# A change to a kernel

A Trainium2 kernel in raw Bass. Each change is traced through the code before it is run; then its result is given, and at the end why.

## The inputs

From the reference program:

~~~python
D_MODEL = 1024
BATCH = 1
SEQ = 512
DEPTH = 1
N_MIXERS = 2
EPS = 1e-6
DSW_PATTERNS = ((128, 1), (512, 4), (2048, 16))
DSW_GROUPS = len(DSW_PATTERNS)
DSW_HEADS = 16
DSW_HEAD_DIM = D_MODEL // DSW_HEADS
DSW_IN_DIM = 3 * DSW_GROUPS * DSW_HEADS * DSW_HEAD_DIM
GLA_HEADS = 4
GLA_DK = D_MODEL // 2
GLA_DV = D_MODEL
GLA_HK = GLA_DK // GLA_HEADS
GLA_HV = GLA_DV // GLA_HEADS
GLA_GATE_RANK = 16
GLA_TAU = 16.0
GLA_CHUNK = 64
GLA_SPLITS = (GLA_DK, 2 * GLA_DK, 2 * GLA_DK + GLA_DV, 2 * GLA_DK + GLA_DV + GLA_GATE_RANK)
GLA_IN_DIM = 2 * GLA_DK + 2 * GLA_DV + GLA_GATE_RANK
FFN_DIM = 2816
CONV_WIDTH = 3
N_ATTN_LAYERS = (DEPTH + 1) // N_MIXERS
N_GLA_LAYERS = DEPTH // N_MIXERS
kernel_name = "hybrid_dilated_attn_gla_convffn_adaln"
_drawn_inputs = setup_inputs
def setup_inputs(seed: int = 0) -> dict:
    key = jax.random.key(seed)
    ks = jax.random.split(key, 20)
    D, F = D_MODEL, FFN_DIM
    def nrm(k, shape, scale):
        return jax.random.normal(k, shape, jnp.float32) * scale
    return {
        "x": nrm(ks[0], (BATCH, SEQ, D), 1.0),
        "c": nrm(ks[1], (BATCH, D), 1.0),
        "w_ada": nrm(ks[2], (DEPTH, D, 6 * D), 0.5 * D ** -0.5),
        "b_ada": nrm(ks[3], (DEPTH, 6 * D), 0.01),
        "norm_mix": 1.0 + nrm(ks[4], (DEPTH, D), 0.01),
        "norm_ffn": 1.0 + nrm(ks[5], (DEPTH, D), 0.01),
        "attn_w_in": nrm(ks[6], (N_ATTN_LAYERS, D, DSW_IN_DIM), D ** -0.5),
        "attn_w_out": nrm(ks[7], (N_ATTN_LAYERS, D, D), D ** -0.5),
        "gla_w_in": nrm(ks[8], (N_GLA_LAYERS, D, GLA_IN_DIM), D ** -0.5),
        "gla_w_gate": nrm(ks[9], (N_GLA_LAYERS, GLA_GATE_RANK, GLA_DK), GLA_GATE_RANK ** -0.5),
        "gla_b_gate": nrm(ks[10], (N_GLA_LAYERS, GLA_DK), 0.01),
        "gla_norm": 1.0 + nrm(ks[11], (N_GLA_LAYERS, GLA_HV), 0.01),
        "gla_w_out": nrm(ks[12], (N_GLA_LAYERS, GLA_DV, D), GLA_DV ** -0.5),
        "ffn_w_up": nrm(ks[13], (DEPTH, D, 2 * F), D ** -0.5),
        "ffn_conv_w": nrm(ks[14], (DEPTH, CONV_WIDTH, F), CONV_WIDTH ** -0.5),
        "ffn_conv_b": nrm(ks[15], (DEPTH, F), 0.01),
        "ffn_w_down": nrm(ks[16], (DEPTH, F, D), F ** -0.5),
        "norm_final": 1.0 + nrm(ks[17], (D,), 0.01),
    }
def setup_inputs(seed=0):
    import zlib
    import numpy as np
    out = dict(_drawn_inputs(seed))
    spreads = {}
    factors = {'b_ada': 6.331, 'norm_mix': 8.0, 'norm_ffn': 8.0, 'ffn_conv_b': 8.0, 'norm_final': 5.746}
    for name, (base, spread) in spreads.items():
        noise = np.random.default_rng([zlib.crc32(name.encode()), seed]).standard_normal(out[name].shape)
        drawn = base * np.exp(spread * noise) if base else spread * noise
        out[name] = __import__('jax').numpy.asarray(drawn.astype(out[name].dtype))
    for name, factor in factors.items():
        out[name] = (out[name] * factor).astype(out[name].dtype)
    return out
~~~

## The kernel

This version passes the check below. Parts that the changes do not touch are left out, as marked.

~~~python
from contextlib import ExitStack
import concourse.bass as bass
from concourse import mybir
F32 = mybir.dt.float32
F32R = mybir.dt.float32r
ACT = mybir.ActivationFunctionType
ALU = mybir.AluOpType
AX = mybir.AxisListType
P = 128
T = 512
D = 1024
KT = D // P
NT = T // P
H, E = 16, 64
PAIRS = H // 2
GROUPS = 3
FF = 2816
FT = FF // P
HALF = T // 2
QUAD = 32
EPS = 1e-6
SCORE_SCALE = float(E) ** -0.5
MASKED = -3.0e38
ROOT_STEPS = 6
MIX_STEPS = 8
STRIPS = 3 * GROUPS
RING = 3
# ... lines 28 to 37 stand in the diff
ROWS_B = 4 * FT
def strip_of(s):
    if s < GROUPS:
        return "v", s
    return "qk"[(s - GROUPS) % 2], (s - GROUPS) // 2
# ... lines 43 to 49 left out
def decoder_layer(nc, x, c, w_ada, b_ada, norm_mix, norm_ffn, attn_w_in, attn_w_out,
# ... lines 51 to 55 left out
    w_qkv = attn_w_in[0].rearrange("(t p) n -> p t n", p=P)
# ... lines 57 to 60 left out
    with ctx:
        def tensor(scope, name, shape, dt=F32):
            return scope.enter_context(nc.sbuf_tensor(name, shape, dt))
        def sem(name):
            return ctx.enter_context(nc.semaphore(name))
        xT = tensor(ctx, "xT", [P, KT, T])
        raw = tensor(ctx, "raw", [P, RING, KT, P])
        wh = tensor(ctx, "wh", [P, FRING, KT, P], F32R)
        wl = tensor(ctx, "wl", [P, FRING, KT, P], F32R)
        ident = tensor(ctx, "ident", [P, P])
        ones = tensor(ctx, "ones", [P, P])
        mask = tensor(ctx, "mask", [P, 2, HALF])
        cols_a = tensor(ctx, "cols_a", [P, ROWS_A])
        cols_b = tensor(ctx, "cols_b", [P, ROWS_B])
        mod_raw = tensor(ctx, "mod_raw", [P, MOD])
        mod = tensor(ctx, "mod", [P, MOD])
        gain = tensor(ctx, "gain", [P, 2, KT])
        cond = tensor(ctx, "cond", [P, 5, KT])
# ... lines 79 to 84 left out
        root = tensor(ctx, "root", [P, ROOT_STEPS + 1, 3 * NT])
# ... lines 86 to 97 left out
        ol = tensor(scope_a, "ol", [P, PAIRS, T], F32R)
        hh = tensor(scope_a, "hh", [P, KT, T], F32R)
        hl = tensor(scope_a, "hl", [P, KT, T], F32R)
# ... lines 101 to 113 stand in the diff
        scope_f = ExitStack()
        sq2 = tensor(scope_f, "sq2", [P, 2, T])
        sq_sum = tensor(scope_f, "sq_sum", [P, T])
# ... lines 117 to 131 left out
        scope_e = ExitStack()
        out_n = tensor(scope_e, "out_n", [P, NT, D])
        nfin = tensor(scope_e, "nfin", [P, D])
# ... lines 135 to 140 stand in the diff
        ada1_in = [sem(f"ada1_in{i}") for i in range(len(ADA1) * KT // 2)]
        raw_in = [sem(f"raw_in{i}") for i in range(RING)]
# ... lines 143 to 161 stand in the diff
        tail_done = sem("tail_done")
        acc_step = sem("acc_step")
        y_done = sem("y_done")
# ... lines 165 to 185 left out
        TURN_V_AT = {3: 0, 5: 1, 7: 2}
        ADA_READ_AT = {0: 0, 1: 1, 2: 2, 3: 3, 5: 4, 6: 5, 7: 6, 8: 7}
        ADA_AT = 10
# ... lines 189 to 195 stand in the diff
        OUT_AHEAD = 4
        out_banks = banks[0:OUT_AHEAD]
# ... lines 198 to 214 stand in the diff
            return isinstance(n, int) and n == 0
        def is_last(n):
            return isinstance(n, int) and n == PAIRS - 1
        def qkv_bank(n, par, s):
            return banks[s] if is_first(n) and s in (2, 3) else proj[(par + s) % 2]
        def qkv_slot(n, s):
            return RING if is_first(n) and s == RING else s % RING
        def split_at(n, h):
# ... lines 223 to 236 stand in the diff
            return slice(at, at + n) if isinstance(at, int) else bass.ds(at, n)
        def bodies(eng, body):
            body(0, 0, True, False)
# ... lines 240 to 244 left out
        def p_blocks(j):
            tiles = (2 * (j % 2), 2 * (j % 2) + 1)
            return [(b, part) for b in tiles for part in range(2) if not (j == 0 and b == 0 and part == 0)]
        def tile_of(t, f):
            at = slice(f, f + 1) if isinstance(f, int) else bass.ds(f, 1)
# ... lines 250 to 288 left out
        def _(sp):
            sp.dma_start(cond[:, 0, :], c_cols).then_inc(c_in, 16)
            for i in range(NT):
                sp.dma_start(x_nat[:, i, :], x_rows[i]).then_inc(x_in[i], 16)
            ada1_src = ada[:, :, 0:MOD1 * P].rearrange("p t (g n) -> p t g n", g=2)
# ... lines 294 to 319 stand in the diff
                    ada_loads = (4, 7) if first else (2, 5)
                    if s in ada_loads:
                        half = ada_loads.index(s)
# ... lines 323 to 336 stand in the diff
                load_strips(n, False)
            for o in range(OUT_STRIPS):
                g = QKV_STRIPS + o
                sp.wait_ge(h_ready, g - RING + 1)
                sp.wait_ge(l_ready, g - RING + 1)
                sp.dma_start(raw[:, g % RING], w_o[:, :, P * o:P * (o + 1)]).then_inc(raw_in[g % RING], 16)
            def up_columns(f, u):
                return w_up[:, :, columns(sp, FF * u + P * f, P)]
            for j in range(FRAW):
                sp.wait_ge(h_ready, QKV_STRIPS + OUT_STRIPS - 1 + j)
                sp.wait_ge(l_ready, QKV_STRIPS + OUT_STRIPS - 1 + j)
                sp.dma_start(raw[:, j], up_columns(0, j)).then_inc(fraw_in[j], 16)
            with sp.Fori(1, FT) as f:
                for u in range(2):
# ... lines 351 to 353 left out
                    sp.dma_start(raw[:, u], src).then_inc(fraw_in[u], 16)
            with sp.Fori(0, FT // 2) as m:
                for u in range(2):
# ... lines 357 to 360 left out
                    sp.dma_start(raw[:, u].rearrange("p t n -> p (t n)"), src).then_inc(fraw_in[u], 16)
# ... lines 362 to 365 left out
                for m, done, value in ((i + NT, out_done, i + 1), (i, (out_pool_done, out_a_done)[i // 2], i % 2 + 1)):
                    sp.wait_ge(done, value)
                    sp.dma_start(out_rows[i][:, T * (m // 4):T * (m // 4 + 1)], out_part(out_n, m)).then_inc(stored, 16)
# ... lines 369 to 374 stand in the diff
            nc.gpsimd.memset(same[:], 0.0).then_inc(const_done, 1)
            pool.wait_ge(const_done, 4)
            nc.gpsimd.affine_select(out=ident[:], in_=ident[:], compare_op=ALU.not_equal, fill=1.0, base=0,
                                    pattern=[[-1, P]], channel_multiplier=1).then_inc(const_done, 1)
            view = same[:].rearrange("p (a i) -> p a i", i=4)
            nc.gpsimd.affine_select(out=view, in_=view, compare_op=ALU.not_equal, fill=1.0, base=0,
                                    pattern=[[0, P // 4], [-1, 4]], channel_multiplier=1).then_inc(const_done, 1)
            pool.wait_ge(const_done, 6)
            for r in range(4):
                if r:
                    pool.wait_ge(const_done, 6 + 2 * r)
                part = mask[QUAD * r:QUAD * (r + 1), 0]
                nc.gpsimd.affine_select(out=part[:, 0:P], in_=part[:, 0:P], compare_op=ALU.is_ge, fill=MASKED,
                                        base=-r, pattern=[[1, P]], channel_multiplier=-4).then_inc(const_done, 1)
                nc.gpsimd.affine_select(out=part[:, P:HALF], in_=part[:, P:HALF], compare_op=ALU.is_ge, fill=MASKED,
                                        base=r, pattern=[[-1, P]], channel_multiplier=4).then_inc(const_done, 1)
            pool.wait_ge(const_done, 14)
            for g in range(2):
# ... lines 393 to 413 stand in the diff
                    pool.wait_ge(shifted, (KT * hf + t) // 2 + 1)
                    nc.gpsimd.tensor_tensor(fl[:, t, tokens], xs2[:, t // 2 % 2], fh[:, t, tokens].bitcast(F32),
                                            ALU.subtract).then_inc(low_done[0], 1)
            pool.wait_ge(gained, 2)
            pool.wait_ge(rstd_step, 3)
            for i in (0, 1):
                nc.gpsimd.tensor_scalar(out_part(out_n, i), out_part(out_n, i),
                                        root[:, ROOT_STEPS, 2 * NT + i:2 * NT + i + 1], 0.0, ALU.mult, ALU.add
                                        ).then_inc(out_pool_done, 1)
        @block.tensor
        def _(pe):
            pe.wait_ge(const_done, 16)
            for i in range(NT):
                pe.wait_ge(x_in[i], 16)
            for t in range(KT):
                if t >= 4:
                    pe.wait_ge(start_taken, t - 3)
                for i in range(NT):
                    last = nc.tensor.transpose(banks[t % 4][:, P * i:P * (i + 1)], x_nat[:, i, P * t:P * (t + 1)], ident[:])
                last.then_inc(start_turned, 1)
# ... lines 434 to 479 stand in the diff
                    nc.tensor.matmul(bank[:], wh[:, slot, t], xh[:, t], start=False, stop=False)
                    last = nc.tensor.matmul(bank[:], wh[:, slot, t], xl[:, t], start=False, stop=(t == KT - 1))
                return last
            def make_scores(n, par, d):
                if d == 0:
                    pe.wait_ge(strip_taken, STRIPS * n)
                pe.wait_ge(masked, 4 * (n - 1) + d + 1)
                side, tiles = d // 2, (2 * (d % 2), 2 * (d % 2) + 1)
                for b in tiles:
                    at = HALF * (b % 2)
                    if side == 0:
                        lo = P * max(b - 1, 0)
# ... lines 492 to 504 left out
            def turn_values(n, par, g):
                k, use = g % 2, g // 2
                pe.wait_ge(strip_taken, STRIPS * n + g + 1)
# ... lines 508 to 528 left out
            def weigh_values(n, par, u, before):
# ... lines 530 to 536 left out
                for i, (b, part) in enumerate(blocks):
# ... lines 538 to 541 left out
                    first = i == 0 or blocks[i - 1][0] != b
# ... lines 543 to 546 left out
            def out_tiles(o, tiles, tokens=slice(0, T)):
                bank, slot = out_banks[o % 4], out_slot(o)
# ... lines 549 to 560 left out
            def spread_root(hf):
                pe.wait_ge(diag_done, 2 * (hf + 1))
                nc.tensor.matmul(o_acc[hf][:, 0:HALF], ones[:], diag[:, HALF * hf:HALF * (hf + 1)],
                                 start=True, stop=True).then_inc(spread_done, 1)
            def begin_out(steps):
                for o, t in steps:
                    if t == 0:
                        pe.wait_ge(l_ready, QKV_STRIPS + o + 1)
                        if o < 2:
                            pe.wait_ge(strip_taken, QKV_STRIPS - 1 + o)
# ... lines 571 to 573 left out
                        pe.wait_ge(ol_done, t + 1)
                    out_tiles(o, (t,))
# ... lines 576 to 589 stand in the diff
                        turn_v_at = TURN_V_FIRST if is_first(n) else TURN_V_AT
                        if h in turn_v_at:
                            turn_values(n, par, turn_v_at[h])
                        if h == (ADA_FIRST if is_first(n) else ADA_AT):
# ... lines 594 to 610 left out
            for hf in range(2):
                tokens = slice(HALF * hf, HALF * (hf + 1))
                for o in range(OUT_AHEAD, OUT_STRIPS):
                    if hf == 0:
                        pe.wait_ge(l_ready, QKV_STRIPS + o + 1)
# ... lines 616 to 637 left out
            def up(i):
                for w in range(2):
                    for u in range(2):
# ... lines 641 to 647 left out
                        bank, slot = banks[2 * w + u], 2 * w + u
# ... lines 649 to 656 left out
            def down(k, u, pair):
# ... lines 658 to 663 left out
                for o in range(KT):
# ... lines 665 to 667 left out
                    at = slice(k, k + 1) if static else bass.ds(k, 1)
# ... lines 669 to 678 left out
            for o in range(KT):
# ... lines 680 to 685 left out
                for m in BACK_AT.get(o, ()):
                    pe.wait_ge(x2_done, 4 if m < 4 else KT if m < 6 else KT + 1)
                    for q in range(4):
                        last = nc.tensor.transpose(y_bank(m)[:, P * q:P * (q + 1)],
                                                   xT[:, 4 * (m // 4) + q, P * (m % 4):P * (m % 4 + 1)], ident[:])
                    last.then_inc(nat_done, 1)
        @block.scalar
        def _(act):
# ... lines 694 to 697 left out
            act.dma_start(rows_b[3 * FT:ROWS_B], ffn_conv_b[0].rearrange("(r p) -> r p", p=P)).then_inc(rows_in, 16)
            act.wait_ge(c_in, 16)
# ... lines 700 to 706 stand in the diff
            def root_of(q, lo, hi):
                act.wait_ge(norm_step, 1 if q == 0 else ROOT_STEPS + 2 * q - 1)
                nc.scalar.activation(root[:, 2, lo:hi], root[:, 1, lo:hi], ACT.Sqrt).then_inc(root_done, 1)
            root_of(0, 0, NT)
            for t in range(KT):
                act.wait_ge(start_turned, t + 1)
                nc.scalar.activation(xT[:, t], banks[t % 4][:], ACT.Copy).then_inc(start_taken, 1)
# ... lines 714 to 722 stand in the diff
                    act.wait_ge(*free)
                nc.scalar.activation(dst, src, ACT.Copy).then_inc(done, 1)
            def split_qkv(n, s):
                g = STRIPS * n + s
                free = None if isinstance(g, int) and g <= RING else (strip_done, g - RING + 1)
# ... lines 728 to 757 stand in the diff
            def body(n, par, project, attend):
                before = 2 if project else 0
                for h in range(HALVES):
                    s = h // 2
                    if project:
                        if split_at(n, h) is not None:
                            split_qkv(n, split_at(n, h))
                        if h % 2 == 1:
                            act.wait_ge(strip_done, STRIPS * n + s + 1)
# ... lines 767 to 771 left out
                            nc.scalar.activation(dst, src, ACT.Copy).then_inc(strip_taken, 1)
# ... lines 773 to 776 left out
                    if attend:
                        if h in SCORE_AT:
# ... lines 779 to 781 left out
                            for b in (2 * (d % 2), 2 * (d % 2) + 1):
                                for hd in range(2):
                                    tile = probs[:, hd, side, b, (P if d == 0 and b == 0 else 0):HALF]
                                    last = nc.scalar.activation(tile, tile, ACT.Exp, bias=nmax[:, side, b, hd:hd + 1],
                                                                scale=SCORE_SCALE, accum_out=stat[:, side, b, 1, hd:hd + 1])
                            last.then_inc(exp_done, 1)
                        if h == 8:
                            act.wait_ge(mix_dve, MIX_STEPS * (n - 1) + 3)
                            nc.scalar.activation(mix[:, 3:5], mix[:, 1:3], ACT.Exp, scale=SCORE_SCALE).then_inc(mix_act, 1)
# ... lines 791 to 795 left out
                if attend:
                    act.wait_ge(pv_done, 8 * n)
                    nc.scalar.activation(o_a[:].rearrange("p (b j r) -> p b j r", b=NT, r=4),
                                         o_acc[0][:].rearrange("p (b r j) -> p b j r", b=NT, r=4),
                                         ACT.Copy).then_inc(oa_copied, 1)
                    act.wait_ge(o_summed, n + 1)
                    nc.scalar.activation(oh[:, bass.ds(n - 1, 1)].rearrange("p a n -> p (a n)"), o_sum[:],
                                         ACT.Copy).then_inc(oh_done, 1)
            bodies(act, body)
            nc.scalar.activation(warm[:, 0:1], ones[:, 0:1], ACT.Sqrt)
            def square(e):
# ... lines 807 to 810 left out
                nc.scalar.activation(sq2[:, e % 2, tokens] if e else sq_sum[:], xT[:, o, tokens], ACT.Square
                                     ).then_inc(sq_done, 1)
# ... lines 813 to 819 stand in the diff
                    if n >= 4:
                        act.wait_ge(low_done[0], (n - 4) // 2 + 1)
                    nc.scalar.activation(xs2[:, t // 2 % 2], xn2[:, t % 4], ACT.Identity, bias=shift).then_inc(shifted, 1)
            for o in range(OUT_AHEAD):
                split_out(split_h, OUT_AHEAD + o, h_ready, wh)
                square(o)
            for e in range(4, 8):
                square(e)
                if e == 5:
                    split_first(split_h, 0, fh_ready, wh)
# ... lines 830 to 846 left out
            def gate_branch(f):
# ... lines 848 to 852 left out
                nc.scalar.activation(tile_of(act_h, f), gate[:], ACT.Copy).then_inc(act_h_done, 1)
            def up(i):
                for w in range(2):
                    f = 2 * i + w
                    for u in range(2):
# ... lines 858 to 861 left out
                        if u == 1:
                            act.wait_ge(fstrip_done, j)
                            nc.scalar.activation(gate_in[:], banks[2 * w][:], ACT.Identity, bias=tap(3, f),
                                                 scale=tap(2, f)).then_inc(tap2_done, 1)
# ... lines 866 to 874 left out
            for m in range(2 * NT):
                act.wait_ge(nat_done, m + 1)
                nc.scalar.activation(out_part(out_n, m), y_bank(m)[:], ACT.Square,
                                     accum_out=ssq_o[:, m % 4, m // 4:m // 4 + 1]).then_inc(ssq_done, 1)
                if m in (5, 7):
                    pair = (m - 5) // 2
                    act.wait_ge(rstd_step, 2 + 3 * pair)
                    lo = 2 * NT + 2 * pair
                    nc.scalar.activation(root[:, 2, lo:lo + 2], root[:, 1, lo:lo + 2], ACT.Sqrt).then_inc(root_o_done, 1)
            for i in (2, 3):
                act.wait_ge(gained, NT)
                act.wait_ge(rstd_step, 6)
                nc.scalar.activation(out_part(out_n, i), out_part(out_n, i), ACT.Copy,
                                     scale=root[:, ROOT_STEPS, 2 * NT + i:2 * NT + i + 1]).then_inc(out_a_done, 1)
        @block.vector
        def _(dve):
            dve.wait_ge(cond_step, 1)
            nc.vector.tensor_scalar(cond[:, 2], cond[:, 1], 1.0, None, ALU.add).then_inc(cond_step, 1)
            dve.wait_ge(cond_step, 2)
# ... lines 894 to 913 stand in the diff
                if e >= 2:
                    dve.wait_ge(sq_added, e - 1)
                nc.vector.tensor_tensor(sq_sum[:, tokens], sq_sum[:, tokens], sq2[:, e % 2, tokens], ALU.add
                                        ).then_inc(sq_added, 1)
            def first_root():
                v, y = root[:, 1, 0:NT], root[:, 3, 0:NT]
                nc.vector.tensor_scalar(v, root[:, 0, 0:NT], 1.0 / D, EPS, ALU.mult, ALU.add).then_inc(norm_step, 1)
                dve.wait_ge(root_done, 1)
                nc.vector.reciprocal(y, root[:, 2, 0:NT]).then_inc(norm_step, 1)
                dve.wait_ge(norm_step, 2)
                nc.vector.tensor_tensor(root[:, 4, 0:NT], y, y, ALU.mult).then_inc(norm_step, 1)
                dve.wait_ge(norm_step, 3)
                nc.vector.tensor_tensor(root[:, 5, 0:NT], root[:, 4, 0:NT], v, ALU.mult).then_inc(norm_step, 1)
                dve.wait_ge(norm_step, 4)
                nc.vector.tensor_scalar(root[:, 0, 0:NT], root[:, 5, 0:NT], -0.5, 1.5, ALU.mult, ALU.add
                                        ).then_inc(norm_step, 1)
                dve.wait_ge(norm_step, 5)
                nc.vector.tensor_tensor(root[:, ROOT_STEPS, 0:NT], y, root[:, 0, 0:NT], ALU.mult).then_inc(norm_step, 1)
# ... lines 932 to 940 stand in the diff
            def split_qkv(n, s):
                split_l(h_ready, STRIPS * n + s + 1, raw[:, s % RING], wh[:, qkv_slot(n, s)],
                        wl[:, qkv_slot(n, s)], l_ready)
            dve.sem_inc(masked, 1)
            dve.sem_inc(o_summed, 1)
# ... lines 946 to 992 stand in the diff
            def mask_scores(n, d):
                dve.wait_ge(scored, 4 * (n - 1) + d + 1)
                dve.sem_inc(scores_seen, 1)
                side = d // 2
                for b in (2 * (d % 2), 2 * (d % 2) + 1):
                    lo = P if d == 0 and b == 0 else 0
                    for hd in range(2):
                        last = nc.vector.tensor_tensor_reduce(
                            probs[:, hd, side, b, lo:HALF], score[hd][:, HALF * (b % 2) + lo:HALF * (b % 2 + 1)],
# ... lines 1002 to 1005 left out
                nc.vector.tensor_scalar(nmax[:, side, b:b + 2], stat[:, side, b:b + 2, 0], -SCORE_SCALE, None,
                                        ALU.mult).then_inc(nmax_done, 1)
# ... lines 1008 to 1015 left out
            def body(n, par, project, attend):
                before = 2 if project else 0
                for h in range(HALVES):
# ... lines 1019 to 1043 left out
                    if attend:
                        if h in SCORE_AT:
                            mask_scores(n, SCORE_AT[h])
                        if h == 8:
# ... lines 1048 to 1057 left out
                            nc.vector.tensor_tensor(mix[:, 1], stat[:, :, :, 0], mix[:, 0], ALU.subtract).then_inc(mix_dve, 1)
                            nc.vector.tensor_tensor(mix[:, 2], swap[:, ::-1, :, 0], mix[:, 0],
                                                    ALU.subtract).then_inc(mix_dve, 1)
                        if h == 9:
                            dve.wait_ge(mix_act, n)
                            nc.vector.tensor_tensor(mix[:, 5], stat[:, :, :, 1], mix[:, 3], ALU.mult).then_inc(mix_dve, 1)
                            nc.vector.tensor_tensor(mix[:, 6], swap[:, ::-1, :, 1], mix[:, 4], ALU.mult).then_inc(mix_dve, 1)
                            dve.wait_ge(mix_dve, MIX_STEPS * (n - 1) + 5)
                            nc.vector.tensor_tensor(mix[:, 7], mix[:, 5], mix[:, 6], ALU.add).then_inc(mix_dve, 1)
# ... lines 1067 to 1069 left out
                            nc.vector.tensor_tensor(mix[:, 5], mix[:, 3], mix[:, 8], ALU.mult).then_inc(mix_dve, 1)
# ... lines 1071 to 1081 left out
                if attend:
                    dve.wait_ge(oa_copied, n)
                    nat = "p (b j r) -> p b j r"
                    nc.vector.tensor_tensor(o_sum[:].rearrange(nat, b=NT, r=4), o_a[:].rearrange(nat, b=NT, r=4),
                                            o_acc[1][:].rearrange("p (r b j) -> p b j r", b=NT, r=4),
                                            ALU.add).then_inc(o_summed, 1)
                    dve.wait_ge(oh_done, n)
                    at = bass.ds(n - 1, 1)
                    nc.vector.tensor_tensor(ol[:, at].rearrange("p a n -> p (a n)"), o_sum[:],
                                            oh[:, at].rearrange("p a n -> p (a n)").bitcast(F32),
                                            ALU.subtract).then_inc(ol_done, 1)
# ... lines 1093 to 1111 left out
            def second_mean(hf):
                lo = NT + 2 * hf
# ... lines 1114 to 1116 left out
            def second_root(hf):
                lo = NT + 2 * hf
# ... lines 1119 to 1208 left out
            def last_root(pair):
                lo = 2 * NT + 2 * pair
                at = slice(2 * pair, 2 * pair + 2)
# ... lines 1212 to 1262 left out
~~~

## The check

Each version is built for the chip and then run in the instruction-level simulator with its race detector on. The run must end, and the outputs must be finite and agree with the reference within bounds. A version can fail by a data race, a semaphore race, a deadlock, NaN or inf, wrong values, a read of memory that it has not written, or a refusal by the build. The simulator fills memory that was never written with NaN and refuses most reads of bytes that still belong to an earlier tile.

## Change 1, to the kernel above

~~~diff
--- before.py
+++ after.py
@@ -28,10 +28,11 @@
 QKV_STRIPS = PAIRS * STRIPS
 OUT_STRIPS = KT
 FRAW, FRING = 2, 4
+FIRST = 4
+COND = 32
 UP_STRIPS = 2 * FT
 PT_RING = 4
 MOD = 6 * KT
-MIDDLE = (2, 6)
 MOD1 = 2 * KT
 ADA1 = ((0, 2), (2, 4), (4, 6), (6, 8))
 ROWS_A = MOD + 2 * KT
@@ -101,13 +102,14 @@
         scope_a.close()
         scope_s = ExitStack()
         ada1 = tensor(scope_s, "ada1", [P, 2, KT, D // 2])
-        acc1 = tensor(scope_s, "acc1", [P, MOD1 * P])
         x_nat = tensor(scope_s, "x_nat", [P, NT, D])
-        xr_nat = tensor(scope_s, "xr_nat", [P, NT, D])
-        xr = tensor(scope_s, "xr", [P, KT, T])
+        late = tensor(scope_s, "late", [P, NT, D])
         rows_a = tensor(scope_s, "rows_a", [ROWS_A, P])
         rows_b = tensor(scope_s, "rows_b", [ROWS_B, P])
-        xn = tensor(scope_s, "xn", [P, 2, T])
+        xn = tensor(scope_s, "xn", [P, 4, T])
+        cond_m = tensor(scope_s, "cond_m", [P, KT, COND])
+        mod_rows = tensor(scope_s, "mod_rows", [P, 2, T])
+        diag1 = tensor(scope_s, "diag1", [P, T])
         other = tensor(scope_s, "other", [P, P])
         same = tensor(scope_s, "same", [4, P])
         scope_s.close()
@@ -135,6 +137,7 @@
         scope_e.close()
         banks = [ctx.enter_context(nc.psum_tensor(f"bank{i}", [P, T], F32)) for i in range(8)]
         proj, score, turn, o_acc = banks[0:2], banks[2:4], banks[4:6], banks[6:8]
+        spread1, rows_bank, cols_bank = banks[5], banks[6], banks[7]
         squares = banks[5]
         x_in = [sem(f"x_in{i}") for i in range(NT)]
         c_in, rows_in, nfin_in = sem("c_in"), sem("rows_in"), sem("nfin_in")
@@ -143,19 +146,19 @@
         ada_in = sem("ada_in")
         const_done = sem("const_done")
         cond_step, mod_step = sem("cond_step"), sem("mod_step")
-        acc1_step, weighted, pool_acc1_step = sem("acc1_step"), sem("weighted"), sem("pool_acc1_step")
+        cond_zero, rows_done, rows_copied = sem("cond_zero"), sem("rows_done"), sem("rows_copied")
         start_turned = sem("start_turned")
         start_taken = sem("start_taken")
         sq_done, sq_summed, sq_added = sem("sq_done"), sem("sq_summed"), sem("sq_added")
         row_squares = sem("row_squares")
         norm_step, root_done = sem("norm_step"), sem("root_done")
         low_done = [sem("low_done0"), sem("low_done1")]
-        middle_xn, middle_low = sem("middle_xn"), sem("middle_low")
-        pool_xr_done, shifted = sem("pool_xr_done"), sem("shifted")
-        xr_done, diag_done, spread_done = sem("xr_done"), sem("diag_done"), sem("spread_done")
+        shifted = sem("shifted")
+        diag1_done, spread1_done = sem("diag1_done"), sem("spread1_done")
+        diag_done, spread_done = sem("diag_done"), sem("spread_done")
         xn_done = sem("xn_done")
         hh_done, hl_done = sem("hh_done"), sem("hl_done")
-        mod1_done, mod1_taken = sem("mod1_done"), sem("mod1_taken")
+        mod1_done = sem("mod1_done")
         same_done = sem("same_done")
         h_ready, l_ready = sem("h_ready"), sem("l_ready")
         strip_done, strip_taken = sem("strip_done"), sem("strip_taken")
@@ -189,7 +192,7 @@
         TURN_P_AT = {12: 0, 14: 1, 15: 2, 16: 3}
         PV_AT = {14: 0, 15: 1, 16: 2, 17: 3}
         HALVES = 2 * STRIPS
-        TURN_V_FIRST = {6: 0, 7: 1, 8: 2}
+        TURN_V_FIRST = {8: 0, 9: 1, 10: 2}
         ADA_READ_FIRST = {4: 0, 5: 1, 6: 2, 7: 3, 12: 4, 13: 5, 14: 6, 15: 7}
         ADA_FIRST = 17
         FILL_AT = {1: 3, 3: 3, 5: 3, 7: 10, 12: 3, 14: 1, 15: 1, 17: 4}
@@ -198,17 +201,9 @@
         fill_steps = [(o, t) for o in range(OUT_AHEAD) for t in range(KT - 1)]
         X1_STEPS = ([(o, slice(0, T)) for o in range(OUT_AHEAD)] +
                     [(o, slice(HALF * hf, HALF * (hf + 1))) for hf in range(2) for o in range(OUT_AHEAD, OUT_STRIPS)])
-        def start_bank(c):
-            return banks[(5, 6, 7, 4)[c]]
         BACK_AT = {4: (0,), 5: (1,), 6: (2, 3), 7: (4, 5, 6, 7)}
         def out_part(t, m):
             return t[:, m % 4, T * (m // 4):T * (m // 4 + 1)]
-        def outer_before(t):
-            return t if t < MIDDLE[1] else t - (MIDDLE[1] - MIDDLE[0])
-        def low_of(t):
-            if MIDDLE[0] <= t < MIDDLE[1]:
-                return middle_low, t - MIDDLE[0] + 1
-            return hl_done, outer_before(t) + 1
         def y_bank(o):
             return banks[(o + 4) % 8]
         def is_first(n):
@@ -223,14 +218,14 @@
             if h % 2:
                 return None
             if is_first(n) and h < 8:
-                return h // 2 + 3 if h < 6 else None
+                return h // 2 + FIRST if h < 4 else None
             return h // 2 + 2
         def out_slot(o):
             return {2: 3, 3: 2}.get(o, o % FRING)
         def ada1_slice(c, t):
             if c < 2:
                 return ada1[:, c, t]
-            return (x_nat, xr_nat)[c - 2][:, t // 2, D // 2 * (t % 2):D // 2 * (t % 2 + 1)]
+            return (x_nat, late)[c - 2][:, t // 2, D // 2 * (t % 2):D // 2 * (t % 2 + 1)]
         def of_tiles(t, lo, hi):
             return t[:, 0:MOD1].rearrange("p (g t) -> p g t", g=2)[:, :, lo:hi]
         def columns(eng, at, n):
@@ -294,26 +289,27 @@
             def load_ada1(c):
                 lo, hi = ADA1[c]
                 for t in range(KT):
-                    if c == 2:
-                        sp.wait_ge(xr_done, 2)
-                        sp.wait_ge(pool_xr_done, 2)
+                    if c >= 2 and t == 0:
+                        sp.wait_ge(row_squares, NT)
                         sp.wait_ge(start_turned, KT)
-                    if c == 3:
-                        sp.wait_ge(start_turned, 2 * KT + 1)
                     sp.dma_start(ada1_slice(c, t).rearrange("p (g n) -> p g n", g=2), ada1_src[:, t, :, P * lo:P * hi]
                                  ).then_inc(ada1_in[4 * c + t // 2], 16)
             def load_first(s):
-                sp.dma_start(raw[:, s], w_qkv[:, :, 2 * GROUPS * D + s * D:2 * GROUPS * D + s * D + P]
-                             ).then_inc(raw_in[s], 16)
+                at = 2 * GROUPS * D + s * D if s < GROUPS else 0
+                if s >= RING:
+                    sp.wait_ge(h_ready, s - RING + 1)
+                    sp.wait_ge(l_ready, s - RING + 1)
+                sp.dma_start(raw[:, s % RING], w_qkv[:, :, at:at + P]).then_inc(raw_in[s % RING], 16)
             load_ada1(0)
             load_first(0)
             load_first(1)
+            load_first(2)
             load_ada1(1)
-            load_first(2)
+            load_first(3)
             load_ada1(2)
             load_ada1(3)
             def load_strips(n, first):
-                for s in range(RING if first else 0, STRIPS):
+                for s in range(FIRST if first else 0, STRIPS):
                     kind, g = strip_of(s)
                     at = {"q": 0, "k": 1, "v": 2}[kind] * GROUPS * D + g * D
                     src = w_qkv[:, :, columns(sp, at + P * n, P)]
@@ -323,14 +319,14 @@
                         src_ada = ada[:, half * KT // 2:(half + 1) * KT // 2, columns(sp, MOD1 * P + T * n, T)]
                     sp.wait_ge(h_ready, STRIPS * n + s - RING + 1)
                     sp.wait_ge(l_ready, STRIPS * n + s - RING + 1)
-                    if at == 0:
+                    if at == 0 and not first:
                         sp.sem_inc(strip_seen, 1)
                     sp.dma_start(raw[:, s % RING], src).then_inc(raw_in[s % RING], 16)
                     if s in ada_loads:
                         if not (first and half == 0):
                             sp.wait_ge(acc_step, KT * n + 4 * half)
                         elif first:
-                            sp.wait_ge(*low_of(KT - 1))
+                            sp.wait_ge(hl_done, KT)
                         sp.dma_start(ada_raw[:], src_ada).then_inc(ada_in, 16)
             load_strips(0, True)
             with sp.Fori(1, PAIRS) as n:
@@ -369,6 +365,7 @@
             sp.wait_ge(stored, 16 * 2 * NT)
         @block.gpsimd
         def _(pool):
+            nc.gpsimd.memset(cond_m[:], 0.0).then_inc(cond_zero, 1)
             nc.gpsimd.memset(ident[:], 0.0).then_inc(const_done, 1)
             nc.gpsimd.memset(ones[:], 1.0).then_inc(const_done, 1)
             nc.gpsimd.memset(mask[:], 0.0).then_inc(const_done, 1)
@@ -393,21 +390,6 @@
                 part = mask[:, 1, P * g:P * (g + 1)]
                 nc.gpsimd.affine_select(out=part, in_=part, compare_op=ALU.is_ge, fill=MASKED,
                                         base=0, pattern=[[-1, P]], channel_multiplier=1).then_inc(const_done, 1)
-            pool.wait_ge(norm_step, ROOT_STEPS)
-            for i in (2, 3):
-                nc.gpsimd.tensor_scalar(xr_nat[:, i], x_nat[:, i], root[:, ROOT_STEPS, i:i + 1], 0.0, ALU.mult, ALU.add
-                                        ).then_inc(pool_xr_done, 1)
-            part = acc1[:, 2 * P * ADA1[1][0]:2 * P * ADA1[1][1]]
-            for t in range(1, KT):
-                pool.wait_ge(weighted, t + 1)
-                if t >= 2:
-                    pool.wait_ge(pool_acc1_step, t - 1)
-                nc.gpsimd.tensor_tensor(part, ada1_slice(1, 0) if t == 1 else part, ada1_slice(1, t), ALU.add
-                                        ).then_inc(pool_acc1_step, 1)
-            for t in range(*MIDDLE):
-                pool.wait_ge(middle_xn, t - MIDDLE[0] + 1)
-                nc.gpsimd.tensor_tensor(hl[:, t], xn[:, t % 2], hh[:, t].bitcast(F32), ALU.subtract
-                                        ).then_inc(middle_low, 1)
             for hf in range(2):
                 for t in range(0, KT, 2):
                     tokens = slice(HALF * hf, HALF * (hf + 1))
@@ -434,46 +416,60 @@
             pe.wait_ge(rows_in, 5 * 16)
             nc.tensor.transpose(banks[4][:, 0:ROWS_A], rows_a[:], ident[0:ROWS_A, 0:ROWS_A])
             nc.tensor.transpose(banks[4][:, P:P + ROWS_B], rows_b[:], ident[0:ROWS_B, 0:ROWS_B]).then_inc(start_turned, 1)
-            nc.tensor.matmul(banks[7][:, 0:P], same[:], same[:], start=True, stop=True).then_inc(same_done, 1)
-            pe.wait_ge(xr_done, 2)
-            pe.wait_ge(pool_xr_done, 2)
-            for t in range(KT):
-                pe.wait_ge(start_taken, KT + 2 + t - 3 if t >= 4 else KT - 3 + t)
-                for i in range(NT):
-                    last = nc.tensor.transpose(banks[t % 4][:, P * i:P * (i + 1)], xr_nat[:, i, P * t:P * (t + 1)], ident[:])
-                last.then_inc(start_turned, 1)
             def start_modulation(c):
-                lo, hi = ADA1[c]
-                if c == 1:
-                    pe.wait_ge(pool_acc1_step, KT - 1)
+                if c == 0:
+                    pe.wait_ge(cond_step, 5)
                 else:
-                    pe.wait_ge(acc1_step, KT * max(c, 1))
-                for i in range(2 * (hi - lo)):
-                    at = P * (2 * lo + i)
-                    last = nc.tensor.transpose(start_bank(c)[:, P * i:P * (i + 1)], acc1[:, at:at + P],
-                                               ident[:])
+                    pe.wait_ge(rows_copied, c)
+                for t in range(KT):
+                    if t % 2 == 0:
+                        pe.wait_ge(ada1_in[4 * c + t // 2], 32)
+                    rows = slice(COND * (t % 4), COND * (t % 4 + 1))
+                    last = nc.tensor.matmul(rows_bank[rows, :], cond_m[:, t], ada1_slice(c, t), start=(t < 4), stop=(t >= 4))
+                last.then_inc(rows_done, 1)
+            def start_columns(c):
+                pe.wait_ge(rows_copied, c + 1)
+                if c:
+                    pe.wait_ge(mod_step, 2 * c - 1)
+                for i in range(4):
+                    last = nc.tensor.matmul(cols_bank[:, 4 * c + i:4 * c + i + 1], mod_rows[:, c % 2, P * i:P * (i + 1)],
+                                            ones[:, 0:1], start=True, stop=True)
                 last.then_inc(mod1_done, 1)
-            def start_strips(tiles):
-                for s, t in [(s, t) for t in tiles for s in range(RING)]:
+            def start_tile(t, strips):
+                pe.wait_ge(hh_done, t + 1)
+                for s in strips:
                     if t == 0:
                         pe.wait_ge(l_ready, s + 1)
-                    if s == 0:
-                        pe.wait_ge(*low_of(t))
                     bank = qkv_bank(0, 0, s)
-                    if t == 0:
-                        pe.wait_ge(start_taken, 2 * KT + 2)
                     nc.tensor.matmul(bank[:], wl[:, s, t], hh[:, t], start=(t == 0), stop=False)
                     nc.tensor.matmul(bank[:], wh[:, s, t], hh[:, t], start=False, stop=False)
-                    last = nc.tensor.matmul(bank[:], wh[:, s, t], hl[:, t], start=False, stop=(t == KT - 1))
+                pe.wait_ge(hl_done, t + 1)
+                for s in strips:
+                    last = nc.tensor.matmul(qkv_bank(0, 0, s)[:], wh[:, s, t], hl[:, t], start=False, stop=(t == KT - 1))
                     if t == KT - 1:
                         last.then_inc(strip_done, 1)
+            def start_tiles(tiles, strips):
+                for t in tiles:
+                    start_tile(t, strips)
             start_modulation(0)
-            start_strips((0, 1))
+            pe.wait_ge(diag1_done, NT)
+            nc.tensor.matmul(spread1[:], ones[:], diag1[:], start=True, stop=True).then_inc(spread1_done, 1)
+            start_columns(0)
+            pe.wait_ge(start_taken, KT + 2)
+            nc.tensor.matmul(banks[4][:, 0:P], same[:], same[:], start=True, stop=True).then_inc(same_done, 1)
+            start_tiles((0, 1), range(RING))
             start_modulation(1)
+            start_columns(1)
+            start_tiles((2, 3), range(RING))
+            start_tiles((0, 1, 2, 3), (RING,))
             start_modulation(2)
-            start_strips((2, 3))
+            start_columns(2)
+            start_tiles((4, 5), range(FIRST))
             start_modulation(3)
-            start_strips((4, 5, 6, 7))
+            start_columns(3)
+            for s in range(FIRST):
+                start_tiles((6, 7), (s,))
+            pe.wait_ge(same_done, 2)
             def half_strip(bank, slot, half, xh, xl):
                 for t in range(half * KT // 2, (half + 1) * KT // 2):
                     nc.tensor.matmul(bank[:], wl[:, slot, t], xh[:, t], start=(t == 0), stop=False)
@@ -576,14 +572,13 @@
             def body(n, par, project, attend):
                 before = 2 if project else 0
                 filled = 0
-                for h in range(2 * RING if is_first(n) else 0, HALVES):
+                for h in range(2 * FIRST if is_first(n) else 0, HALVES):
                     s = h // 2
                     if project:
                         g = STRIPS * n + s
                         if h % 2 == 0:
                             pe.wait_ge(l_ready, g + 1)
-                            if not (is_first(n) and s == RING):
-                                pe.wait_ge(strip_taken, g - 1)
+                            pe.wait_ge(strip_taken, s - RING if is_first(n) and s < FIRST + 2 else g - 1)
                         last = half_strip(qkv_bank(n, par, s), qkv_slot(n, s), h % 2, hh, hl)
                         if h % 2 == 1:
                             last.then_inc(strip_done, 1)
@@ -700,7 +695,7 @@
             nc.scalar.activation(cond[:, 1], cond[:, 0], ACT.Exp, scale=-1.0).then_inc(cond_step, 1)
             for i in range(NT):
                 act.wait_ge(x_in[i], 16)
-                nc.scalar.activation(xr_nat[:, i], x_nat[:, i], ACT.Square, accum_out=root[:, 0, i:i + 1]
+                nc.scalar.activation(late[:, i], x_nat[:, i], ACT.Square, accum_out=root[:, 0, i:i + 1]
                                      ).then_inc(row_squares, 1)
             act.wait_ge(const_done, 4)
             nc.scalar.activation(warm[:, 2:3], ones[:, 0:1], ACT.Sqrt)
@@ -714,9 +709,6 @@
             act.wait_ge(start_turned, KT + 1)
             nc.scalar.activation(cols_a[:], banks[4][:, 0:ROWS_A], ACT.Copy).then_inc(start_taken, 1)
             nc.scalar.activation(cols_b[:], banks[4][:, P:P + ROWS_B], ACT.Copy).then_inc(start_taken, 1)
-            for t in range(KT):
-                act.wait_ge(start_turned, KT + 2 + t)
-                nc.scalar.activation(xr[:, t], banks[t % 4][:], ACT.Copy).then_inc(start_taken, 1)
             def split_h(sem_in, value, src, dst, free, done):
                 act.wait_ge(sem_in, value)
                 if free is not None:
@@ -728,30 +720,27 @@
                 slot = qkv_slot(n, s)
                 split_h(raw_in[s % RING], 16 * (GROUPS * n + s // RING + 1), raw[:, s % RING], wh[:, slot],
                         free, h_ready)
-            def weigh_ada1(t):
-                act.wait_ge(ada1_in[4 + t // 2], 32)
-                for k in (t, t + 1):
-                    nc.scalar.activation(ada1_slice(1, k), ada1_slice(1, k), ACT.Copy, scale=cond[:, 4, k:k + 1]
-                                         ).then_inc(weighted, 1)
+            def copy_rows(c):
+                act.wait_ge(rows_done, c + 1)
+                if c >= 2:
+                    act.wait_ge(mod1_done, c - 1)
+                nc.scalar.activation(mod_rows[:, c % 2], rows_bank[:], ACT.Copy).then_inc(rows_copied, 1)
             def start_high(c):
-                act.wait_ge(mod_step, 2 * (c + 1))
                 for t in range(*ADA1[c]):
-                    nc.scalar.activation(hh[:, t], xr[:, t], ACT.Identity, bias=mod[:, t:t + 1],
-                                         scale=gain[:, 0, t:t + 1]).then_inc(hh_done, 1)
-                    if t in range(*MIDDLE):
-                        act.wait_ge(*low_of(t - 2))
-                        nc.scalar.activation(xn[:, t % 2], xr[:, t], ACT.Identity, bias=mod[:, t:t + 1],
-                                             scale=gain[:, 0, t:t + 1]).then_inc(middle_xn, 1)
+                    act.wait_ge(xn_done, t + 1)
+                    nc.scalar.activation(hh[:, t], xn[:, t % 4], ACT.Identity, bias=mod[:, t:t + 1]).then_inc(hh_done, 1)
+            copy_rows(0)
             split_qkv(0, 0)
             split_qkv(0, 1)
-            weigh_ada1(0)
-            weigh_ada1(2)
             start_high(0)
             split_qkv(0, 2)
-            weigh_ada1(4)
-            weigh_ada1(6)
-            for c in (1, 2, 3):
-                start_high(c)
+            copy_rows(1)
+            start_high(1)
+            split_qkv(0, 3)
+            copy_rows(2)
+            start_high(2)
+            copy_rows(3)
+            start_high(3)
             def take_turn(n, use, dst):
                 act.wait_ge(turned[1], turns_before(n) + use + 1)
                 nc.scalar.activation(dst, turn[1][:], ACT.Copy).then_inc(turn_taken[1], 1)
@@ -813,7 +802,7 @@
             def high_part(hf, t):
                 tokens = slice(HALF * hf, HALF * (hf + 1))
                 n = KT * hf + t
-                act.wait_ge(xn_done, outer_before(KT) + n + 1)
+                act.wait_ge(xn_done, KT + n + 1)
                 shift = mod[:, 3 * KT + t:3 * KT + t + 1]
                 nc.scalar.activation(fh[:, t, tokens], xn2[:, t % 4], ACT.Identity, bias=shift).then_inc(hh_done, 1)
                 if t % 2 == 0:
@@ -894,20 +883,9 @@
             nc.vector.reciprocal(cond[:, 3], cond[:, 2]).then_inc(cond_step, 1)
             dve.wait_ge(cond_step, 3)
             nc.vector.tensor_tensor(cond[:, 4], cond[:, 0], cond[:, 3], ALU.mult).then_inc(cond_step, 1)
-            dve.wait_ge(cond_step, 4)
-            def accumulate(c, slices=range(KT)):
-                lo, hi = ADA1[c]
-                part = acc1[:, 2 * P * lo:2 * P * hi]
-                for t in slices:
-                    if t % 2 == 0:
-                        dve.wait_ge(ada1_in[4 * c + t // 2], 32)
-                    if t == 0:
-                        nc.vector.tensor_scalar(part, ada1_slice(c, 0), cond[:, 4, 0:1], None, ALU.mult
-                                                ).then_inc(acc1_step, 1)
-                    else:
-                        dve.wait_ge(acc1_step, KT * max(c - 1, 0) + t)
-                        nc.vector.scalar_tensor_tensor(part, ada1_slice(c, t), cond[:, 4, t:t + 1], part,
-                                                       ALU.mult, ALU.add).then_inc(acc1_step, 1)
+            dve.wait_ge(cond_zero, 1)
+            nc.vector.tensor_tensor(cond_m[:, :, 0], cond[:, 0], cond[:, 3], ALU.mult).then_inc(cond_step, 1)
+            dve.wait_ge(cond_step, 5)
             def add_square(e):
                 tokens = X1_STEPS[e][1]
                 dve.wait_ge(sq_done, e + 1)
@@ -932,9 +910,10 @@
                 dve.wait_ge(norm_step, ROOT_STEPS)
             dve.wait_ge(row_squares, NT)
             first_root()
-            for i in range(2):
-                nc.vector.tensor_scalar(xr_nat[:, i], x_nat[:, i], root[:, ROOT_STEPS, i:i + 1], None, ALU.mult
-                                        ).then_inc(xr_done, 1)
+            dve.wait_ge(const_done, 16)
+            for i in range(NT):
+                nc.vector.tensor_scalar(diag1[:, P * i:P * (i + 1)], ident[:], root[:, ROOT_STEPS, i:i + 1], None, ALU.mult
+                                        ).then_inc(diag1_done, 1)
             def split_l(ready, value, src, high, dst, done):
                 dve.wait_ge(ready, value)
                 nc.vector.tensor_tensor(dst, src, high.bitcast(F32), ALU.subtract).then_inc(done, 1)
@@ -946,47 +925,46 @@
             def start_gains(c):
                 lo, hi = ADA1[c]
                 dve.wait_ge(mod1_done, c + 1)
-                nc.vector.tensor_reduce(of_tiles(mod_raw, lo, hi),
-                                        start_bank(c)[:].rearrange("p (g t n) -> p g t n", g=2, n=P), AX.X, ALU.add
-                                        ).then_inc(mod1_taken, 1)
-                dve.wait_ge(mod1_taken, c + 1)
                 dve.wait_ge(start_taken, KT + 2)
-                nc.vector.tensor_tensor(of_tiles(mod, lo, hi), of_tiles(mod_raw, lo, hi), of_tiles(cols_a, lo, hi), ALU.add
-                                        ).then_inc(mod_step, 1)
+                nc.vector.tensor_tensor(of_tiles(mod, lo, hi), cols_bank[:, 4 * c:4 * (c + 1)].rearrange("p (g t) -> p g t", g=2),
+                                        of_tiles(cols_a, lo, hi), ALU.add).then_inc(mod_step, 1)
                 dve.wait_ge(mod_step, 2 * c + 1)
                 nc.vector.scalar_tensor_tensor(gain[:, 0, lo:hi], mod[:, KT + lo:KT + hi], 1.0,
                                                cols_a[:, MOD + lo:MOD + hi], ALU.add, ALU.mult).then_inc(mod_step, 1)
                 dve.wait_ge(mod_step, 2 * (c + 1))
-            def start_tiles(c):
+            def start_norm(c):
+                if c == 0:
+                    dve.wait_ge(spread1_done, 1)
                 for t in range(*ADA1[c]):
-                    dve.wait_ge(start_taken, KT + 2 + t + 1)
-                    if t >= 2:
-                        dve.wait_ge(*low_of(t - 2))
-                    nc.vector.tensor_scalar(xn[:, t % 2], xr[:, t], gain[:, 0, t:t + 1], mod[:, t:t + 1],
-                                            ALU.mult, ALU.add).then_inc(xn_done, 1)
-                    dve.wait_ge(xn_done, outer_before(t) + 1)
+                    if t >= 4:
+                        dve.wait_ge(hl_done, t - 3)
+                    nc.vector.scalar_tensor_tensor(xn[:, t % 4], xT[:, t], gain[:, 0, t:t + 1], spread1[:],
+                                                   ALU.mult, ALU.mult).then_inc(xn_done, 1)
+            def start_low(c):
+                for t in range(*ADA1[c]):
                     dve.wait_ge(hh_done, t + 1)
-                    nc.vector.tensor_tensor(hl[:, t], xn[:, t % 2], hh[:, t].bitcast(F32), ALU.subtract
-                                            ).then_inc(hl_done, 1)
-            accumulate(0)
+                    nc.vector.scalar_tensor_tensor(hl[:, t], xn[:, t % 4], mod[:, t:t + 1], hh[:, t].bitcast(F32),
+                                                   ALU.add, ALU.subtract).then_inc(hl_done, 1)
+            start_gains(0)
+            start_norm(0)
             split_qkv(0, 0)
-            start_gains(0)
             split_qkv(0, 1)
-            start_tiles(0)
+            start_low(0)
+            split_qkv(0, 2)
             dve.wait_ge(same_done, 1)
             dve.wait_ge(const_done, 16)
-            nc.vector.tensor_scalar(other[:], banks[7][:, 0:P], 1.0, -MASKED, ALU.subtract, ALU.mult).then_inc(same_done, 1)
+            nc.vector.tensor_scalar(other[:], banks[4][:, 0:P], 1.0, -MASKED, ALU.subtract, ALU.mult).then_inc(same_done, 1)
             dve.wait_ge(same_done, 2)
             nc.vector.tensor_tensor(mask[:, 1, P:HALF], mask[:, 1, P:HALF], other[:], ALU.min).then_inc(same_done, 1)
             dve.wait_ge(same_done, 3)
-            split_qkv(0, 2)
-            accumulate(2, range(0, 6))
             start_gains(1)
-            accumulate(2, range(6, KT))
-            start_gains(2)
-            accumulate(3)
-            start_gains(3)
-            start_tiles(3)
+            start_norm(1)
+            split_qkv(0, 3)
+            start_low(1)
+            for c in (2, 3):
+                start_gains(c)
+                start_norm(c)
+                start_low(c)
             def take_turn(n, use, dst):
                 dve.wait_ge(turned[0], turns_before(n) + use + 1)
                 nc.vector.tensor_copy(dst, turn[0][:]).then_inc(turn_taken[0], 1)
~~~

### Trace

1. Hunks in order.
- Constants: `FIRST = 4`, `COND = 32`; `MIDDLE` goes.
- Scope `scope_s`: `acc1`, `xr_nat`, `xr` go; `late`, `cond_m`, `mod_rows`, `diag1` come; `xn` has 4 slots.
- Banks: `spread1` = 5, `rows_bank` = 6, `cols_bank` = 7. Semaphores `cond_zero`, `rows_done`, `rows_copied`, `diag1_done`, `spread1_done` are new.
- `TURN_V_FIRST`, `split_at`, `ada1_slice` and the helpers change.
- SP: four first strips, new waits for slices 2 and 3, `strip_seen` not incremented on the first trip.
- Pool: `cond_m` memset comes; three blocks go.
- PE: modulation by matmul, `start_columns`, `start_tile`, new bank waits.
- ACT: squares into `late`, `copy_rows`, `start_high`, `high_part` count.
- DVE: `cond_m` write, `diag1`, `start_gains`, `start_norm`, `start_low`.

2. Space. Old scope: 32768 + 8192 + 3·16384 + 1024 + 4096 + 1024 = 96256 bytes. New scope: 32768 + 2·16384 + 1024 + 8192 + 1024 + 4096 + 2048 + 1024 = 82944. It shrinks, so it reaches no tensor the old one did not reach.

3. Modulation arithmetic. `cond_m[:, t]` is [128, 32], with only column 0 nonzero. Output rows are 0, 32, 64, 96 for t = 0..3 with `start=True`; t = 4..7 return to them with `start=False`. Do four open groups in one bank clear each other? The Trainium skill (PSUM page) says `first_mm` clears bank × written quadrants, and that groups in different quadrants are independent. Each group owns one quadrant and all 128 rows are written, so `copy_rows` reads no unwritten PSUM. Different column tiles may share a bank.

4. Columns. `mod_rows[:, c % 2, P*i:...]` against `ones[:, 0:1]` sums over partitions, yielding [128, 1] in column 4c+i. The slice order is "(g n)" with 256 columns per g, so i = 0, 1 are shift tiles and i = 2, 3 scale tiles, which is what "p (g t)" expects. Each is a single matmul with `start=True`; clearing bits leaves older data intact.

5. Who initialises `cond_m`? Pool memset increments `cond_zero`; DVE waits 1, writes column 0 and increments `cond_step` to 5; PE waits 5. `cond[:, 3]` was covered by the wait on 3. Closed.

6. Bank reuse. Bank 6: modulation c waits `rows_copied` ≥ c. Bank 7: `start_columns(c)` waits `mod_step` ≥ 2c-1; that is the increment of the read of c-1 (c=1: 1, c=3: 5). `mod_rows` slot c%2: c=2 waits `mod1_done` 1, c=3 waits 2, the readers of slots 0 and 1. Bank 4: the `same` matmul waits `start_taken` 10, after both ACT copies. Its DVE read raises `same_done` to 2, and PE waits 2 before the body turns values there. Bank 5: the last DVE read of `spread1` is t=7, before `hl_done` 8, which PE waits for before its last start tiles. No collision found.

7. `spread1` values. `diag1` block i is ident times the rstd of tokens P·i+k. The ones matmul gives that rstd on every partition at column P·i+k, the token order that the x transposes give `xT`. `start_norm` forms x·gain·rstd with one PSUM input. ACT adds the shift for `hh`, and `start_low` computes (xn + shift) - hh. Correct split.

8. `xn` ring. t = 0..3 need no wait. t=4 waits `hl_done` 1; DVE's low step had waited `hh_done` 1, so ACT's read of slot 0 is over too. t=7 waits 4. DVE's read of its own `xn` is ordered by `hh_done`, since ACT waited for `xn_done`. `mod` is covered by `mod_step` 2(c+1), and `xT` by `start_taken` 10.

9. Strips. Strip 3 is q at column 0, into raw[0], after `h_ready` 1 and `l_ready` 1. Its `raw_in[0]` target is 16·(0+1+1) = 32, and its weight slot is 3. Strip 4 uses raw[1] after `h_ready` 2 and slot 1 after `strip_done` 2. Strip 5 waits 3, strip 6 waits 4. `split_at` gives h=0→4, 2→5, 4 and 6→None, 8→6: no strip repeated or skipped.
Banks: strips 0..3 take banks 0..3. Strip 4 takes bank 0 and waits `strip_taken` 1; strip 5 takes bank 1 and waits 2; strip 6 takes bank 0 and waits 5. Final tiles run strip by strip, so `strip_done` rises 1, 2, 3, 4 in order.

10. Could the start order deadlock? SP issues slice 0, strips 0..2, slice 1, then waits `l_ready` 1. DVE reaches split 0 after `start_gains(0)`, needing only slice 0, rows, x, c and Pool's constants. PE's tile 0 needs `hh_done` 1 and `l_ready` 3. ACT does copy 0, splits 0 and 1, `start_high(0)`, split 2; DVE does norm 0, splits 0 and 1, low 0, split 2. Neither needs a PE tile. PE then does modulation 1, copied by ACT after split 2. DVE runs mask work and gains 1. Strip 3 needs `l_ready` 4, ahead of low 1 on DVE. Slices 2 and 3 wait only on `row_squares` 4 and `start_turned` 8. No cycle.

11. Turn order. `TURN_V_FIRST` is {8, 9, 10} and PE's first body starts at h=8, so no turn is dropped. At h=10 PE needs `strip_taken` 3, which ACT reaches from `strip_done` 3. The wait lines inside the taking code are left out.

12. Memory aliasing. ACT writes x squares to `late` before SP's slice 3 lands there, ordered by `row_squares` 4. `x_nat` is overwritten after `start_turned` 8. Later attention tensors may overlay `scope_s`: the first modulation load waits `hl_done` 8, and strip taking waits `strip_done` 1. Both follow modulation 3, columns 3 and the last `xn` reads. The read of `other` ends at `same_done` 3, which DVE waited for before low 1. Closed.

13. Removed counts. `high_part` waits `xn_done` 8+n+1, and `start_norm` makes 8 increments. After the start `mod_step` is still at 8 and `norm_step` at 6. Is the missing `strip_seen` increment needed? No printed line waits on it; any such wait would be in left-out lines, so this stays a residual risk. The same holds for unseen users of `outer_before` or `low_of`.

14. Weighing. No printed fault is found. The riskiest new access is the four-quadrant accumulation in bank 6 with its copy, closed by the quadrant rule and `pe.wait_ge(rows_copied, c)`. Next is `xn` reuse, closed by `dve.wait_ge(hl_done, t - 3)`. The forecast is a pass, with `strip_seen` as the main doubt.

Verdict before the run: it passes the check (chance of passing: 82 in 100).

### Result

The version passed the check. It also gave the right result on a Trainium2 chip.

## Why change 1 passed

A near version failed with a data race:

~~~text
RaceCondition: Single-core race (core 0)
READ(ident) without proper synchronization with prior op WRITE(ident) which is Pool instruction #11, but this READ is only synchronized with Pool instructions through #9.
Prior Instruction I-337 :  PL TensorScalarAffineSelect out=[dt.float32@ident_set:[[128, 128], [1, 128]]] in=[R[Pool_val_1065353216_338], dt.float32@ident_set:[[128, 128], [1, 128]]] base=0 pattern=[[-1, 128]] channel_multiplier=1 compare_op=AluOpType.not_equal fill_value=nan  update:S[const_done]++1
[cut]
~~~

From that version to this one:

~~~diff
--- before.py
+++ after.py
@@ -453,7 +453,7 @@
                     start_tile(t, strips)
             start_modulation(0)
-            start_columns(0)
             pe.wait_ge(diag1_done, NT)
             nc.tensor.matmul(spread1[:], ones[:], diag1[:], start=True, stop=True).then_inc(spread1_done, 1)
+            start_columns(0)
             pe.wait_ge(start_taken, KT + 2)
             nc.tensor.matmul(banks[4][:, 0:P], same[:], same[:], start=True, stop=True).then_inc(same_done, 1)
@@ -911,4 +911,5 @@
             dve.wait_ge(row_squares, NT)
             first_root()
+            dve.wait_ge(const_done, 16)
             for i in range(NT):
                 nc.vector.tensor_scalar(diag1[:, P * i:P * (i + 1)], ident[:], root[:, ROOT_STEPS, i:i + 1], None, ALU.mult
~~~

The easiest place to break is the new DVE read of `ident` in the `diag1` loop. Pool clears `ident` with a memset, then writes its diagonal in the `ALU.not_equal` `affine_select`. Before the loop DVE's other waits are for `cond_step`, for `cond_zero` (Pool's `cond_m` memset, which precedes every write of `ident`), for `row_squares` and, through `first_root()`, for `norm_step` and `root_done`. ACT's root follows only `act.wait_ge(const_done, 4)`, which covers the four constant memsets and not the select, the fifth increment. Here `dve.wait_ge(const_done, 16)` stands before the loop. Pool raises `const_done` 4 + 2 + 8 + 2 = 16 times, so 16 implies the select has finished.

The near version lacks that wait; it also issues `start_columns(0)` before the `spread1` matmul, an order on PE that changes no read of `ident`. Its message names the `ident` select, Pool instruction #11, and a READ synchronized only through #9. The reading instruction is cut off; it is likely the first `diag1` `tensor_scalar`, with the sync inherited through ACT's wait for 4. DVE's other printed wait for 16 comes later, before `other`. The deciding rule, from the message and the Bass model, is that a read on another engine needs a wait covering the last write. On a chip the race could give a `diag1` without its diagonal and so wrong scales; not run. The old kernel formed `xr_nat` from `x_nat` and `root`, without `ident`. The other risks close: four quadrants of bank 6 hold separate groups, and bank and `xn` reuse have their waits.

The trace in hindsight. The forecast was right. Steps 3, 6, 8 and 10 carried it: quadrant groups, bank reuse, the `xn` ring and the start order, each closed by a quoted or recounted value. The gap is step 7: it says "block i is ident times the rstd" and checks the arithmetic, but never asks which wait orders Pool's write of `ident` before DVE's read, the very place where the near version raced. Step 14 ranks bank 6 and `xn` instead. Step 11 rested partly on left-out taking lines, and step 13 left `strip_seen`, `outer_before` and `low_of` open; the pass settles these for the simulator, and the chip run gave the right result too.

To carry over. When a change lets an engine read a constant that another engine builds in several instructions, check that the reader waits for the last write of it, and do not count a wait inherited through a third engine that covers only the first writes.
